# A change to a kernel

A Trainium2 kernel in raw Bass. Each change is traced through the code before it is run; then its result is given, and at the end why.

## The inputs

From the reference program:

~~~python
D_MODEL = 2048
BATCH = 1
SEQ = 256
DEPTH = 2
N_A_LAYERS = DEPTH // 2
N_B_LAYERS = DEPTH - N_A_LAYERS
HEAD_DIM = 128
ROT_DIM = HEAD_DIM // 4
ROPE_THETA = 500000.0
NORM_EPS = 1e-6
NEG_INF = -1e30
A_PATTERNS = ((128, 1), (512, 4), (2048, 16))
N_A_GROUPS = len(A_PATTERNS)
A_HEADS = 8
A_GROUP_WIDTH = A_HEADS * HEAD_DIM
A_QKV_WIDTH = N_A_GROUPS * 3 * A_GROUP_WIDTH
BAND_BLOCK = 128
B_HEADS = 8
B_QK_WIDTH = B_HEADS * 2 * HEAD_DIM
B_V_DIM = 2 * HEAD_DIM
B_V_WIDTH = B_HEADS * B_V_DIM
Q_BLOCK = 128
D_FF = 4 * D_MODEL
N_MOD = 6
kernel_name = "yoco_dilated_diffattn_adaln_trunk"
~~~

The reference program's inputs, by name, type and shape:

~~~text
x: float32 [1, 256, 2048]
c: float32 [1, 2048]
positions: int32 [1, 256]
ada_w: float32 [2, 2048, 12288]
ada_b: float32 [2, 12288]
norm_g: float32 [2, 2, 2048]
a_w_qkv: float32 [1, 2048, 9216]
a_q_gain: float32 [1, 3, 128]
a_k_gain: float32 [1, 3, 128]
a_w_o: float32 [1, 1024, 2048]
kv_ada_w: float32 [2048, 4096]
kv_ada_b: float32 [4096]
kv_norm_g: float32 [2048]
kv_w_k: float32 [2048, 2048]
kv_w_v: float32 [2048, 2048]
kv_k_gain: float32 [2, 128]
b_w_q: float32 [1, 2048, 2048]
b_q_gain: float32 [1, 2, 128]
b_lambda: float32 [1, 4, 128]
b_subln_g: float32 [1, 256]
b_w_o: float32 [1, 2048, 2048]
mlp_w1: float32 [2, 2048, 8192]
mlp_w2: float32 [2, 8192, 2048]
~~~

## The kernel

This version passes the check below. Parts that the changes do not touch are left out, as marked.

~~~python
import math
from contextlib import ExitStack
import numpy as np
import concourse.bass as bass
from concourse import mybir
P = 128
SEQ = 256
T = SEQ // P
D = 2048
KT = D // P
NC = 512
PK = 2
PIECES = KT // PK
SLOTS = 6
ADA_SLOTS = 2
# ... lines 16 to 35 left out
def dots_until(*sections):
    return (2 + max(SECTIONS.index(x) + 1 for x in sections)) * KT
# ... lines 38 to 46 left out
    def up(self, k=1):
        self.n += k
        return self.n
# ... lines 50 to 53 left out
def cols(i, size):
    return slice(i * size, (i + 1) * size)
# ... lines 56 to 72 left out
def trunk(nc, gate_rows, x_in, vecs_in, pos_in, gain_rot_in, gain_cols_in, subg_in, lamb_in, ada_in, bias_cols_in, w_in, out):
    ctx = ExitStack()
    with ctx:
# ... lines 76 to 83 left out
        with nc.sbuf_tensor("w_lo", [P, SLOTS, PK * NC], F32R) as w_lo:
            pass
        w_raw = sb("w_raw", [P, SLOTS, PK * NC])
        w_hi = sb("w_hi", [P, SLOTS, PK * NC], F32R)
        ada_raw = sb("ada_raw", [P, ADA_SLOTS, D])
        c_row = sb("c_row", [P, D])
        gate = sb("gate", [P, 4, NC])
        xs = sb("xs", [P, T, D])
        work = sb("work", [P, 2 * D])
        hT_hi = sb("hT_hi", [P, KT, T * P], F32R)
        hT_lo = sb("hT_lo", [P, KT, T * P], F32R)
        st_a = sb("st_a", [P, T * NC])
        st_b = sb("st_b", [P, T * NC])
        st_x = sb("st_x", [P, T * NC])
# ... lines 98 to 104 left out
        vec = sb("vec", [P, 6, KT])
        c_act = sb("c_act", [P, KT])
        modc = sb("modc", [P, 10, KT])
        biasc = sb("biasc", [P, GATE + GATES, KT])
# ... lines 109 to 147 left out
        with nc.sbuf_tensor("mid_hi", [P, KT, T * P], F32R) as mid_hi, \
                nc.sbuf_tensor("mid_lo", [P, KT, T * P], F32R) as mid_lo:
# ... lines 150 to 152 left out
        vv = sb("vv", [P, T, NC])
# ... lines 154 to 161 left out
        main = [[ctx.enter_context(nc.psum_tensor(f"main{p}{t}", [P, NC], F32)) for t in range(T)] for p in range(2)]
        tr = [ctx.enter_context(nc.psum_tensor(f"tr{b}", [P, NC], F32)) for b in range(2)]
        sc = ctx.enter_context(nc.psum_tensor("sc", [P, NC], F32))
        ov = ctx.enter_context(nc.psum_tensor("ov", [P, NC], F32))
        sta = st_a[:, :].rearrange("p (t n) -> p t n", t=T)
        stb = st_b[:, :].rearrange("p (t n) -> p t n", t=T)
        stx = st_x[:, :].rearrange("p (t n) -> p t n", t=T)
        gate_flat = gate[:, :, :].rearrange("p n c -> p (n c)")
# ... lines 170 to 176 left out
        raw_in = [sem(f"raw_in{s}") for s in range(SLOTS)]
        hi_done = sem("hi_done")
        lo_done = sem("lo_done")
        mm_done = sem("mm_done")
# ... lines 181 to 189 left out
        modulated = sem("modulated")
        hT_split = sem("hT_split")
# ... lines 192 to 210 left out
        def _(sp):
            n = Counts()
            def weight_piece():
                n["w"].up()
                s = (n["w"].n - 1) % SLOTS
                sp.wait_ge(mm_done, n["w"].n)
                sp.dma_start(w_raw[:, s, :], wv[n["w"].n - 1]).then_inc(raw_in[s], 16)
# ... lines 218 to 222 left out
            def gate_write(g):
                sp.wait_ge(gate_turn, g + 1)
                for q in range(4):
                    sp.dma_start(gate_parts[g, q], gate_turned[32 * q:32 * q + KT, g, :]).then_inc(gate_out, 16)
# ... lines 227 to 231 left out
            def chunk(ch, pieces=PIECES, ada=(), then={}):
                for j in range(pieces):
                    weight_piece()
                    if (ch, j) in ada:
                        ada_piece()
                    if j in then:
                        then[j]()
# ... lines 239 to 246 left out
            for j in range(PIECES):
# ... lines 248 to 252 left out
                if j == 0:
                    sp.dma_start(pos_i[:, :], pos_in).then_inc(small_in, 16)
                    sp.dma_start(st_a[:, 0:NC], lamb_in.partition_broadcast(P)).then_inc(small_in, 16)
            n["ada"].up(2 * KT)
# ... lines 257 to 281 left out
            for _ in range(2):
# ... lines 283 to 287 left out
            for c in range(3):
                sp.wait_ge(x_done, 4 + 16 + 4 + 12 + c + 1)
                sp.dma_start(rows[:, :, cols(c, NC)], xs[:, :, cols(c, NC)]).then_inc(stored, 16)
            for t in range(T):
                sp.wait_ge(*((x_half, 4), (x_done, 4 + 16 + 4 + 16))[t])
                sp.dma_start(rows[:, t, cols(3, NC)], xs[:, t, cols(3, NC)]).then_inc(stored, 16)
            sp.wait_ge(stored, 5 * 16)
        @block.tensor
        def _(pe):
# ... lines 297 to 303 left out
            def gemm(par, pairs, hi, lo, side=None, ready=None):
                claim_main(par)
                for j in range(pairs):
                    n["w"].up()
                    s = (n["w"].n - 1) % SLOTS
                    if ready:
                        ready(j)
                    pe.wait_ge(lo_done, n["w"].n)
                    for k in range(PK):
                        kt = PK * j + k
                        wc = slice(k * NC, (k + 1) * NC)
                        for t in range(T):
                            acc_ps, tc = main[par][t], slice(t * P, (t + 1) * P)
                            pe.matmul(acc_ps[:, :], hi[:, kt, tc], w_hi[:, s, wc], start=(kt == 0), stop=False)
                            pe.matmul(acc_ps[:, :], hi[:, kt, tc], w_lo[:, s, wc], start=False, stop=False)
                            last = pe.matmul(acc_ps[:, :], lo[:, kt, tc], w_hi[:, s, wc], start=False,
                                             stop=(kt == PK * pairs - 1))
                    last.then_inc(mm_done, 1)
                    for step in (side or {}).get(j, ()):
                        step()
            def piece(par, pairs, hi, lo, j, s, tiles):
                for k in range(PK):
                    kt, wc = PK * j + k, cols(k, NC)
                    for t in tiles:
                        acc_ps, tc = main[par][t], cols(t, P)
                        pe.matmul(acc_ps[:, :], hi[:, kt, tc], w_hi[:, s, wc], start=(kt == 0), stop=False)
                        pe.matmul(acc_ps[:, :], hi[:, kt, tc], w_lo[:, s, wc], start=False, stop=False)
                        last = pe.matmul(acc_ps[:, :], lo[:, kt, tc], w_hi[:, s, wc], start=False,
                                         stop=(kt == PK * pairs - 1))
                return last
            def next_piece():
                n["w"].up()
                pe.wait_ge(lo_done, n["w"].n)
                return (n["w"].n - 1) % SLOTS
            def unit(u):
# ... lines 339 to 342 left out
                for k in range(2 * PK):
                    last = pe.transpose(tr[b][:, cols(k, P)], stx[:, b, cols(k, P)], ident[:, :])
                last.then_inc(hT_full, 1)
            def gemm_leave(par, pairs, hi, lo, side=None, units=True):
                claim_main(par)
                for j in range(pairs - HOLD):
                    piece(par, pairs, hi, lo, j, next_piece(), range(T)).then_inc(mm_done, 1)
# ... lines 350 to 356 left out
                for j, s in held:
                    piece(par, pairs, hi, lo, j, s, (1,)).then_inc(mm_done, 1)
# ... lines 359 to 362 left out
            def gemm_arrive(par):
                claim_main(par)
                made = n["split"].n
                n["split"].up(2 * HOLD + PIECES - HOLD)
                held = []
                for j in range(HOLD):
                    held.append((j, next_piece()))
                    pe.wait_ge(hT_split, made + j + 1)
                    piece(par, PIECES, hT_hi, hT_lo, *held[-1], (0,))
# ... lines 372 to 374 left out
                for j, s in held:
                    pe.wait_ge(hT_split, made + HOLD + j + 1)
                    piece(par, PIECES, hT_hi, hT_lo, j, s, (1,)).then_inc(mm_done, 1)
# ... lines 378 to 381 left out
                for j in range(HOLD, PIECES):
                    s = next_piece()
                    pe.wait_ge(hT_split, made + HOLD + j + 1)
                    piece(par, PIECES, hT_hi, hT_lo, j, s, range(T)).then_inc(mm_done, 1)
# ... lines 386 to 391 left out
            def build(pairs=PIECES, source=None, modulate=True, ahead=4, between=0):
                first, made, made_split = [n["tr0"].n, n["tr1"].n], [0], n["split"].n
                n["split"].up(pairs if modulate else 0)
# ... lines 395 to 405 left out
                def ready(j):
                    if modulate:
                        pe.wait_ge(hT_split, made_split + j + 1)
# ... lines 409 to 411 left out
                for _ in range(ahead):
# ... lines 413 to 486 left out
                    claim_tr(j % 2)
                    head_claim[j] = n[f"tr{j % 2}"].n
                    if source is None:
                        pe.wait_ge(staged, n["staged"].up())
                        last = pair_transposes(j % 2, lambda k, t: stx[:, j % 2, (t * PK + k) * P:(t * PK + k + 1) * P])
                    else:
                        last = pair_transposes(j % 2, lambda k, t: source(PK * j + k, t))
                    last.then_inc(hT_full, 1)
                return step
            def first_two(pairs, early, side):
                order = [(c, j) for js in (range(early), range(early, pairs)) for c in range(2) for j in js]
                for i, (c, j) in enumerate(order):
                    if j == 0:
                        claim_main(c)
                    s = next_piece()
                    if c == 0:
                        pe.wait_ge(tr_free[j % 2], head_claim[j] + 1)
                    piece(c, pairs, hT_hi, hT_lo, j, s, range(T)).then_inc(mm_done, 1)
                    for step in side.get(i, ()):
                        step()
            qk = {3: [qk_transposes]}
            pe.sem_inc(mm_done, SLOTS)
            pe.wait_ge(consts, 2)
            pe.wait_ge(vec_in, 16)
            claim_tr(0)
            pe.transpose(tr[0][:, 0:96], cols_in[0:96, :], ident[0:96, 0:96]).then_inc(vec_full, 1)
            def spread_c():
                for q in range(4):
                    for k in range(4):
                        last = pe.matmul(c_banks[q][:, cols(k, P)], c_act[:, 4 * q + k:4 * q + k + 1].to_broadcast([P, P]),
                                         ident[:, :], start=True, stop=True)
                    last.then_inc(c_wide, 1)
            def first_transposes(j):
                claim_tr(j % 2)
                pe.wait_ge(staged, n["staged"].up())
                pair_transposes(j % 2, lambda k, t: stx[:, j % 2, (t * PK + k) * P:(t * PK + k + 1) * P]
                                ).then_inc(hT_full, 1)
            def first_piece(j, part):
                if j == 0 and part < 2:
                    claim_main(1 - part)
# ... lines 527 to 545 stand in the diff
            for j in range(2):
                first_transposes(j)
            for j in range(PIECES):
                for part in range(3):
# ... lines 550 to 555 stand in the diff
                    gemm(1, *h, side=also(attn_a(1, 1)[1], qk))
                    gemm(0, *h, side=qk)
                    gemm(1, *h)
                else:
                    gemm(1, *h, side={1: [qk_transposes], 5: [qk_transposes]})
                scores_, values_ = attn_a(0, 1)
                gemm(0, *h, side=also(scores_, qk))
                early = {}
                if last:
                    ahead = attn_a(1, 0)[0]
                    early = {5: ahead[0],
                             6: [*ahead[1], head_transposes(0), head_transposes(1)],
                             7: ahead[2]}
                gemm(1, *h, side=also(values_, qk, early))
                if not last:
                    gemm(0, *h, side=attn_a(1, 1)[0])
            for g in range(GROUPS):
                group(g, g == GROUPS - 1)
            scores_, values_ = attn_a(1, 1)
            scores_[3][0]()
            first_two(PIECES // 2, 2, {1: values_[0], 2: values_[1] + values_[2],
                                       3: [head_transposes(2), pv_pair(1, 1, 1, (1, 0))],
                                       4: [head_transposes(3)]})
            gemm(0, PIECES // 2, hT_hi, hT_lo)
            gemm_leave(1, PIECES // 2, hT_hi, hT_lo)
            def mlp(final):
                gemm_arrive(0)
                def block(last=False):
                    first = [n["tr0"].n, n["tr1"].n]
                    def hidden(par):
                        def step():
                            pe.wait_ge(read_out[par], n[f"ro{par}"].n + 1)
                            for kp in range(2):
                                claim_tr(kp)
                                pair_transposes(
                                    kp, lambda k, t: sta[:, t, (PK * kp + k) * P:(PK * kp + k + 1) * P]
                                ).then_inc(mid_full, 1)
                        return step
                    def mid_ready(j):
                        pe.wait_ge(tr_free[j % 2], first[j % 2] + j // 2 + 2)
# ... lines 596 to 606 left out
                for _ in range(3):
# ... lines 608 to 613 left out
            kept_split = n["split"].n
            n["split"].up(PIECES)
            gemm(0, *h, side=qk, ready=lambda j: pe.wait_ge(hT_split, kept_split + j + 1))
            gemm(1, *h, side=qk)
            def heads(kt, t):
                return head_out[:, kt // 2, t, (kt % 2) * P:(kt % 2 + 1) * P]
# ... lines 620 to 642 left out
        def _(act):
            n = Counts()
            def split():
                n["w"].up()
                fills, s = divmod(n["w"].n - 1, SLOTS)
                act.wait_ge(raw_in[s], 16 * (fills + 1))
                act.activation(w_hi[:, s, :], w_raw[:, s, :], ACT.Copy).then_inc(hi_done, 1)
            def chunk(pieces, side=None):
                for j in range(pieces + 1):
                    for step in (side or {}).get(j, ()):
                        step()
                    if j < pieces:
                        split()
            def ended(back):
                act.wait_ge(mm_done, n["w"].n + SLOTS - back)
# ... lines 658 to 660 left out
            def qk_stats(par, back=4, places=None):
                def step():
                    ended(back)
                    for t in range(T):
                        for m in range(MAPS):
                            i = t * MAPS + m
                            square = places[t][:, m * P:(m + 1) * P] if places else st_b[:, i * P:(i + 1) * P]
                            last = act.activation(square, main[par][t][:, m * P:(m + 1) * P],
                                                  ACT.Square, accum_out=ssq[:, i:i + 1])
                    chained(last)
                    act.activation(rms[:, :], ssq[:, :], ACT.Sqrt, bias=eps_t[:, :], scale=1.0 / HD).then_inc(rms_done, 1)
                return step
            def qk_scale(par):
                def step():
                    act.wait_ge(rstd_done, n["rstd"].up())
                    act.wait_ge(qk_full, n["qk"].n)
                    for t in range(T):
                        for m in range(MAPS):
                            i = t * MAPS + m
                            last = act.activation(sta[:, t, m * P:(m + 1) * P], main[par][t][:, m * P:(m + 1) * P],
                                                  ACT.Copy, scale=rstd[:, i:i + 1])
                    last.then_inc(scaled, 1)
                    act.wait_ge(scaled, n["scaled"].up())
                    act.sem_inc(read_out[par], 1)
                return step
            def move_tile0(dst, first, kinds=1):
                def step():
                    n["qk"].up(2)
                    act.wait_ge(qk_full, n["qk"].n - 1)
                    source = tr[0][:, :].rearrange("p (m n) -> p m n", m=MAPS)
                    for c in range(kinds):
                        last = act.activation(dst[:, c::kinds, 0:P], source[:, c::kinds, :], ACT.Copy,
                                              scale=gain_cols[:, first + c:first + c + 1])
                    last.then_inc(tr_free[0], 1)
                return step
# ... lines 696 to 720 left out
            def move_pt():
                n["pt"].up(2)
                act.wait_ge(pt_full, n["pt"].n - 1)
                act.activation(pT[:, 0, :], tr[0][:, 0:3 * P], ACT.Copy).then_inc(tr_free[0], 1)
            def sub_stats():
                act.wait_ge(ov_full, n["ov"].up())
                act.activation(st_b[:, 0:2 * HD], ov[:, 0:2 * HD], ACT.Square, accum_out=ssv[:, 0:1])
                chained(act.activation(st_b[:, 2 * HD:4 * HD], ov[:, 2 * HD:4 * HD], ACT.Square, accum_out=ssv[:, 1:2]))
                act.activation(rmsv[:, :], ssv[:, :], ACT.Sqrt, bias=eps_t[:, :],
                               scale=1.0 / (2 * HD)).then_inc(sub_rms, 1)
            def squares(c):
                if n["sq"].n:
                    act.wait_ge(x_sq, n["sq"].n)
                for t, bank in enumerate((sc, ov)):
                    last = act.activation(bank[:, :], xs[:, t, cols(c, NC)], ACT.Square, accum_out=ssx[:, t, c:c + 1])
                n["sq"].up()
                last.then_inc(x_sq, 1)
            def squares_of(c):
                def step():
                    act.wait_ge(x_done, n["x"].up())
                    squares(c)
                return step
            def root():
                act.wait_ge(x_sum, n["xs"].up())
                act.activation(rmsx[:, :], sumx[:, :], ACT.Sqrt, bias=eps_t[:, :], scale=1.0 / D).then_inc(x_rms, 1)
            def first_values():
                ended(7)
                act.activation(vv[:, 0, :], sc[:, :], ACT.Copy).then_inc(sc_free, 1)
                act.activation(vv[:, 1, :], ov[:, :], ACT.Copy).then_inc(ov_free, 1)
            def dots(count):
                act.wait_ge(ada_used, ADA_SLOTS + count)
            def high(j, sections, first=False, back=4):
                bank = tr[j % 2]
                def step():
                    if j == 0 and not first:
                        ended(back)
                    n["hT"].up()
                    act.wait_ge(hT_full, n["hT"].n)
                    source = bank[:, :]
# ... lines 760 to 765 stand in the diff
                            g_col, s_col = (modc[:, x, PK * j + k:PK * j + k + 1] for x in sections)
                            part = slice(k * T * P, (k + 1) * T * P)
                            last = act.activation(stb[:, j % 2, part], bank[:, part], ACT.Identity, bias=s_col,
                                                  scale=g_col)
                        last.then_inc(modulated, 1)
                        act.wait_ge(modulated, n["modulated"].up())
                        source = stb[:, j % 2, :]
                    act.activation(hT_hi[:, PK * j:PK * (j + 1), :].rearrange("p k n -> p (k n)"), source,
                                   ACT.Copy).then_inc(hi_part, 1)
                return step
            def kept_high(j, sections):
                def step():
                    if j == 0:
                        dots(dots_until(*sections))
                    ended(PIECES)
                    act.wait_ge(hT_split, n["modulated"].n - 1)
                    for k in range(PK):
                        kt = PK * j + k
                        g_col, s_col = (modc[:, x, kt:kt + 1] for x in sections)
                        last = act.activation(stb[:, j % 2, cols(k, T * P)], xnT[:, kt, :], ACT.Identity, bias=s_col,
                                              scale=g_col)
                    last.then_inc(modulated, 1)
                    act.wait_ge(modulated, n["modulated"].up())
                    act.activation(hT_hi[:, PK * j:PK * (j + 1), :].rearrange("p k n -> p (k n)"), stb[:, j % 2, :],
                                   ACT.Copy).then_inc(hi_part, 1)
                return step
            def stage_heads(j):
                def step():
                    act.wait_ge(den_inv, j)
                    for t in range(T):
                        for k in range(PK):
                            m = PK * j + k
                            last = act.activation(stx[:, j % 2, (t * PK + k) * P:(t * PK + k + 1) * P],
                                                  group_out[:, m, t, :], ACT.Copy, scale=rden[:, m * T + t:m * T + t + 1])
                    last.then_inc(staged, 1)
                return step
            def load_sqrt():
                act.activation(scratch_a[:, :], eps_t[:, :], ACT.Sqrt)
            def tile_root(t):
                def step():
# ... lines 806 to 808 left out
                    act.activation((sc, ov)[t][:, :], xs[:, t, cols(3, NC)], ACT.Square,
# ... lines 810 to 816 left out
            def high_unit(u, sections):
                t, quad = divmod(u, 2)
                def step():
# ... lines 820 to 822 left out
                    act.wait_ge(hT_split, n["modulated"].n - 2 * u + 2 * max(u - 1, 0))
                    for j in (2 * quad, 2 * quad + 1):
                        for k in range(PK):
                            part = cols(PK * (j % 2) + k, P)
                            g_col, s_col = (modc[:, x, PK * j + k:PK * j + k + 1] for x in sections)
                            last = act.activation(stb[:, u % 2, part], tr[u % 2][:, part], ACT.Identity, bias=s_col,
                                                  scale=g_col)
                        last.then_inc(modulated, 1)
                        act.wait_ge(modulated, n["modulated"].up())
                        act.activation(hT_hi[:, PK * j:PK * (j + 1), cols(t, P)],
                                       stb[:, u % 2, cols(j % 2, PK * P)].rearrange("p (k n) -> p k n", k=PK),
                                       ACT.Copy).then_inc(hi_part, 1)
                return step
            def arrive(before, sections):
                units = [high_unit(u, sections) for u in range(2 * T)]
                side = {2: [load_sqrt, *before, tile_root(0), units[0]], 3: [units[1], tile_root(1)], 4: units[2:4]}
                for j in range(HOLD, PIECES):
                    side[j + 1] = [high(j, sections)]
                return side
            def tables():
                act.wait_ge(lam_dot, 1)
                act.activation(lam[:, 2:4], lam[:, 0:2], ACT.Exp).then_inc(lam_exp, 1)
                act.wait_ge(trig, 1)
                for t in range(T):
                    ang = small[:, t * HALF:(t + 1) * HALF].unsqueeze(1)
                    mag = small[:, (T + t) * HALF:(T + t + 1) * HALF].unsqueeze(1)
                    maps = slice(t * MAPS, (t + 1) * MAPS)
                    act.activation(sin8[:, maps, 0, :], ang.to_broadcast([P, MAPS, HALF]), ACT.Sin, scale=-1.0)
                    act.activation(sin8[:, maps, 1, :], ang.to_broadcast([P, MAPS, HALF]), ACT.Sin)
                    last = act.activation(cos8[:, maps, :].rearrange("p m (h e) -> p (m h) e", h=2),
                                          mag.to_broadcast([P, 2 * MAPS, HALF]), ACT.Sin, bias=hpi_t[:, :], scale=-1.0)
                last.then_inc(trig_done, 1)
            act.wait_ge(eps_set, 1)
            act.activation(scratch_a[:, :], eps_t[:, :], ACT.Exp)
            act.wait_ge(vec_done, 1)
            act.activation(c_act[:, :], vec[:, V_C, :], ACT.Exp, scale=-1.0).then_inc(c_exp, 1)
            for q in range(2):
                act.wait_ge(c_wide, q + 1)
                act.activation(c_row[:, cols(q, NC)], c_banks[q][:, :], ACT.Copy).then_inc(c_spread, 1)
            act.wait_ge(x_in_done, 16)
            for c in range(4):
# ... lines 864 to 884 stand in the diff
                               8: [move_tile0(k4, GROUPS + g)]})
                if not last:
                    chunk(PIECES, {4: [values(1)], 8: [exps()]})
            for g in range(GROUPS):
                group(g, g == GROUPS - 1)
            heads = [high(j, None, back=SLOTS) for j in range(PIECES)]
            chunk(PIECES // 2, {3: heads[0:2], 4: [values(1), exps(), move_pt]})
            chunk(PIECES // 2, {2: [move_pt, stage_heads(2)], 3: [heads[2], stage_heads(3)], 4: [heads[3]]})
            for c in range(2):
                chunk(PIECES // 2, {4: [squares_of(c)]})
            def mlp(final, sections):
                chunk(PIECES, arrive([squares_of(2)], sections))
                def block(last=False):
                    def relu(par):
                        def step():
                            ended(4)
                            for t in range(T):
                                last = act.activation(sta[:, t, :], main[par][t][:, :], ACT.Relu)
                            last.then_inc(relu_done, 1)
                            act.wait_ge(relu_done, n["relu"].up())
                            for t in range(T):
                                last = act.activation(sta[:, t, :], sta[:, t, :], ACT.Square)
                            last.then_inc(read_out[par], 1)
                        return step
                    def mid(c):
                        def step():
                            for kp in range(2):
                                act.wait_ge(mid_full, n["mid"].up())
                                kt = 4 * c + PK * kp
                                act.activation(mid_hi[:, kt:kt + PK, :],
                                               tr[kp][:, :].rearrange("p (k n) -> p k n", k=PK),
                                               ACT.Copy).then_inc(hi_part, 1)
                        return step
                    for c in range(1, 4):
                        chunk(PIECES, {4: [relu(1 - c % 2)], 7: [mid(c - 1)]})
                    chunk(PIECES, {4: [relu(1)], 7: [mid(3)]})
                    for c in range(1, 4):
                        chunk(PIECES, {6: [squares_of(c - 1)]} if last and not final else None)
                    if not last:
# ... lines 924 to 926 left out
                for _ in range(2):
# ... lines 928 to 930 left out
            for ch in range(4):
                chunk(PIECES, {4: [qk_stats(1 - ch % 2)], 5: [qk_scale(1 - ch % 2)],
                               8: [move_tile0(qT[:, (ch - 1) * MAPS:ch * MAPS, :], 8, 2)]} if ch
                      else arrive([], (S_SCALE_T1, S_SHIFT_T1)))
            side = {j + 1: [kept_high(j, (S_SCALE_KV, S_SHIFT_KV))] for j in range(PIECES)}
            side[4].append(qk_stats(1, places=(sc, ov)))
            side[5].append(qk_scale(1))
            side[8].append(move_tile0(qT[:, 3 * MAPS:4 * MAPS, :], 8, 2))
            chunk(PIECES, side)
            n["ov"].up(4 * GROUPS)
            chunk(PIECES, {4: [qk_stats(0)], 5: [qk_scale(0)], 8: [move_tile0(k4, 6, 2)]})
            for u in range(1, 4):
                chunk(PIECES, {4: [values(1)], 7: [exps_of(0)], 8: [exps_of(1)]})
                chunk(PIECES, {4: [qk_stats(0), move_pt], 5: [qk_scale(0)], 6: [sub_stats],
                               8: [move_tile0(k4, 6, 2), sub_stats]})
# ... lines 946 to 951 left out
        def _(dve):
# ... lines 953 to 956 left out
            def split():
                n["w"].up()
                s = (n["w"].n - 1) % SLOTS
                dve.wait_ge(hi_done, n["w"].n)
                dve.tensor_tensor(w_lo[:, s, :], w_raw[:, s, :], w_hi[:, s, :].bitcast(F32),
                                  ALU.subtract).then_inc(lo_done, 1)
            def dot(piece, section, kt):
                out = gate_cols[:, section - GATE, kt:kt + 1] if section >= GATE else modc[:, section, kt:kt + 1]
                gain = vec[:, V_G + GAIN_OF[section], kt:kt + 1] if section in GAIN_OF else 1.0
                dve.tensor_tensor_reduce(piece, piece, c_row[:, :], gain, biasc[:, section, kt:kt + 1], ALU.mult, ALU.add,
                                         out).then_inc(ada_used, 1)
            def ada_piece():
                fills, s = divmod(n["landed"].n, ADA_SLOTS)
                i, kt = divmod(n["landed"].n, KT)
                n["landed"].up()
                dve.wait_ge(ada_in[s], 16 * (fills + 1))
                dot(ada_raw[:, s, :], SECTIONS[i], kt)
                if SECTIONS[i] >= GATE and kt == KT - 1:
                    dve.wait_ge(ada_used, ADA_SLOTS + 2 * KT + n["landed"].n)
                    g = SECTIONS[i] - GATE
                    dve.transpose(gate_turned[:, g, :], gate_cols[:, g, :]).then_inc(gate_turn, 1)
            def first_ada(j, a):
                i = FIRST_PIECES * j + a
                fills, s = divmod(i, len(ada_start))
                dve.wait_ge(ada_start_in[s], 16 * (fills + 1))
                dot(ada_start[s], (S_SHIFT_T0, S_SCALE_T0)[a // PK], PK * j + a % PK)
            def chunk(ch, pieces, side=None, ada=()):
                for j in range(pieces + 1):
                    for step in (side or {}).get(j, ()):
                        step()
                    if j < pieces:
                        split()
                        if (ch, j) in ada:
                            ada_piece()
# ... lines 991 to 1035 left out
            def negate_max(head):
                def step():
                    dve.wait_ge(sc_free, n["sc"].n + 1)
                    dve.tensor_scalar(neg8[:, cols(head, 4)], m8[:, cols(head, 4)], -1.0, None,
# ... lines 1040 to 1048 left out
            def merged():
                settled()
                dve.sem_inc(den_inv, 1)
# ... lines 1052 to 1066 left out
            def mix(h):
                def step():
                    dve.wait_ge(p_done, n["p"].up(2))
                    chained(dve.reciprocal(r8[:, cols(h, 4)], d8[:, cols(h, 4)]))
                    r = r8[:, cols(h, 4)].rearrange("p (c t) -> p c t", t=T)
# ... lines 1072 to 1093 left out
            def low(j, source, done):
                dve.tensor_tensor(hT_lo[:, PK * j:PK * (j + 1), :].rearrange("p k n -> p (k n)"), source,
                                  hT_hi[:, PK * j:PK * (j + 1), :].rearrange("p k n -> p (k n)").bitcast(F32),
                                  ALU.subtract).then_inc(done, 1)
            def pair(j, keep=False):
                def step():
# ... lines 1100 to 1102 left out
                    low(j, stb[:, j % 2, :], hT_split)
# ... lines 1104 to 1107 left out
            def keep_unit(u):
                t, quad = divmod(u, 2)
                def step():
                    dve.tensor_copy(xnT[:, cols(quad, 2 * PK), cols(t, P)],
                                    tr[u % 2][:, :].rearrange("p (k n) -> p k n", n=P)).then_inc(tr_free[u % 2], 1)
                return step
            def kept_low(j):
                def step():
                    dve.wait_ge(hi_part, n["hi"].up())
                    low(j, stb[:, j % 2, :], hT_split)
# ... lines 1118 to 1138 left out
            def stage_unit(u):
                t, quad = divmod(u, 2)
                def step():
                    dve.wait_ge(hT_full, n["hT"].n + u - 1)
                    dve.tensor_scalar(stx[:, u % 2, :], xs[:, t, cols(quad, NC)], rstdx[:, t:t + 1], None,
                                      ALU.mult).then_inc(staged_v, 1)
                return step
            def low_unit(u, keep):
                t, quad = divmod(u, 2)
                def step():
                    for j in (2 * quad, 2 * quad + 1):
# ... lines 1150 to 1152 left out
                        part = hT_hi[:, PK * j:PK * (j + 1), cols(t, P)]
                        dve.tensor_tensor(hT_lo[:, PK * j:PK * (j + 1), cols(t, P)],
                                          stb[:, u % 2, cols(j % 2, PK * P)].rearrange("p (k n) -> p k n", k=PK),
                                          part.bitcast(F32), ALU.subtract).then_inc(hT_split, 1)
                return step
            def leave(t, back=0):
                def step():
# ... lines 1160 to 1164 left out
                    scaled_y = dve.tensor_tensor(sta[:, t, :], main[1][t][:, :], gate[:, 3, :], ALU.mult)
                    chained(scaled_y)
                    if t == 1:
                        dve.sem_inc(read_out[1], 1)
                    xc = xs[:, t, cols(3, NC)]
# ... lines 1170 to 1189 left out
            def ended(back):
                dve.wait_ge(mm_done, n["w"].n + SLOTS - back)
            def update(c, back=4, fresh=False):
                def step():
                    ended(back)
                    if fresh:
                        dve.wait_ge(gate_in, n["gate"].up(16))
                    settled()
                    for t in range(T):
                        last = dve.tensor_tensor(stb[:, t, :], main[c % 2][t][:, :], gate[:, c, :], ALU.mult)
                    last.then_inc(read_out[c % 2], 1)
                    settled()
                    for t in range(T):
                        xc = xs[:, t, cols(c, NC)]
                        last = dve.tensor_tensor(xc, xc, stb[:, t, :], ALU.add)
                    last.then_inc(x_done, 1)
                return step
            dve.sem_inc(ada_used, ADA_SLOTS)
            for done in tr_free:
                dve.sem_inc(done, 1)
# ... lines 1210 to 1220 left out
            dve.sem_inc(vec_done, 1)
# ... lines 1222 to 1231 left out
            for section, g in GAIN_OF.items():
                last = dve.scalar_tensor_tensor(out=biasc[:, section, :], in0=biasc[:, section, :], scalar=1.0,
                                                in1=vec[:, V_G + g, :], op0=ALU.add, op1=ALU.mult)
            chained(last)
            for q in range(2, 4):
                dve.wait_ge(c_wide, q + 1)
                dve.tensor_copy(c_row[:, cols(q, NC)], c_banks[q][:, :]).then_inc(c_spread, 1)
            dve.wait_ge(c_spread, 4)
            for free in read_out:
                dve.sem_inc(free, 1)
            def angles():
                dve.wait_ge(small_in, 16 * 2)
                lm = st_a[:, 0:NC].rearrange("p (a b) -> p a b", a=4)
                dve.tensor_tensor_reduce(gate_flat[:, 0:P], lm[:, 0, :], lm[:, 1, :], 1.0, 0.0, ALU.mult, ALU.add, lam[:, 0:1])
                dve.tensor_tensor_reduce(gate_flat[:, P:2 * P], lm[:, 2, :], lm[:, 3, :], 1.0, 0.0, ALU.mult, ALU.add,
                                         lam[:, 1:2]).then_inc(lam_dot, 1)
                chained(dve.tensor_copy(pos_f[:, :], pos_i[:, :]))
                ang, mag = small[:, 0:T * HALF], small[:, T * HALF:2 * T * HALF]
                for t in range(T):
                    last = dve.tensor_scalar(ang[:, t * HALF:(t + 1) * HALF], inv_freq[:, :], pos_f[:, t:t + 1], None, ALU.mult)
                chained(last)
                magic = 1.5 * 2.0 ** 23
                chained(dve.tensor_scalar(turns[:, :], ang, 1.0 / (2 * math.pi), magic, ALU.mult, ALU.add))
                chained(dve.tensor_scalar(turns[:, :], turns[:, :], -magic, None, ALU.add))
                c1 = 6.28125
                c2 = round((2 * math.pi - c1) * 2 ** 20) / 2 ** 20
                for part in (c1, c2, 2 * math.pi - c1 - c2):
                    chained(dve.scalar_tensor_tensor(out=ang, in0=turns[:, :], scalar=-part, in1=ang, op0=ALU.mult,
                                                     op1=ALU.add))
                chained(dve.tensor_scalar(ang, ang, 3.1415925, -3.1415925, ALU.min, ALU.max))
                chained(dve.tensor_scalar(mag, ang, -1.0, None, ALU.mult))
                dve.tensor_tensor(mag, mag, ang, ALU.max).then_inc(trig, 1)
            for j in range(PIECES):
                first_ada(j, 0)
                if j == 0:
                    sum_x()
                else:
                    pair(j - 1)()
                first_ada(j, 1)
# ... lines 1271 to 1280 stand in the diff
                    dve.wait_ge(lam_exp, 1)
# ... lines 1282 to 1287 stand in the diff
                def step():
                    settled()
                    dve.reciprocal(rden[:, quad * 8:(quad + 1) * 8], den[:, quad, :]).then_inc(den_inv, 1)
                return step
            def group(g, last):
                sc4 = [mask_scores(m, masks[:, g, :]) for m in range(MAPS)]
                def qkv_chunk(c, side):
                    chunk((g, c), PIECES, side, ADA_QKV)
                if g:
                    qkv_chunk(0, {4: [move_pt, invert_rms], 5: [rope(g), merge(1, 0)], 6: [move_pt],
                                  7: [merge(1, 1)], 8: [move_tile1(q4, g)]})
                    qkv_chunk(1, {4: [invert_rms], 5: [rope(GROUPS + g)], 8: [move_tile1(k4, GROUPS + g)]})
                    qkv_chunk(2, {})
                else:
                    qkv_chunk(2, {3: [invert_rms], 4: [rope(g)], 5: [move_tile1(q4, g), invert_rms],
                                  6: [rope(GROUPS + g)], 8: [move_tile1(k4, GROUPS + g)]})
                qkv_chunk(3, {4: [invert_rms, sc4[0]], 5: [rope(g), sc4[1]], 6: [sc4[2]], 7: [sc4[3]],
                              8: [move_tile1(q4, g), running_max(0)]})
                qkv_chunk(4, {4: [move_pt, invert_rms], 5: [rope(GROUPS + g), merge(0, 0)], 6: [move_pt],
                              7: [merge(0, 1)], 8: [move_tile1(k4, GROUPS + g), *([invert_den(0)] if last else [])]})
                if not last:
                    qkv_chunk(5, {4: [sc4[0]], 5: [sc4[1]], 6: [sc4[2]], 7: [sc4[3]], 8: [running_max(1)]})
            dve.wait_ge(consts, 3)
            dve.wait_ge(gain_in, 16 * 3)
            for g in range(GROUPS - 1):
                group(g, False)
            group(GROUPS - 1, True)
            sc4 = [mask_scores(m, masks[:, GROUPS - 1, :]) for m in range(MAPS)]
            lows = [low_of_heads(j) for j in range(PIECES)]
            def all_exps():
                dve.wait_ge(p_done, 2 * MAPS * GROUPS)
            chunk(0, PIECES // 2, {1: [sc4[0]], 2: [sc4[1]], 3: [sc4[2], *lows[0:2]],
                                   4: [sc4[3], running_max(1), all_exps, den_update, move_pt]})
            chunk(1, PIECES // 2, {1: [merge(1, 0, False), merged, move_pt],
                                   2: [merge(1, 1, False), merged, lows[2]], 4: [lows[3]]})
            chunk(2, PIECES // 2, {1: [ada_piece], 2: [update(0, fresh=True)], 3: [ada_piece], 4: [update(1)]})
            chunk(3, PIECES // 2, {4: [update(2)]}, ADA_WO)
            def mlp(ada, first_ada):
                chunk(0, PIECES, arrive(soon=bool(ada)))
                def mid(c):
                    def step():
                        for kp in range(2):
                            dve.wait_ge(mid_full, n["mid"].up())
                            dve.wait_ge(hi_part, n["hi"].up())
                            kt = 4 * c + PK * kp
                            dve.tensor_tensor(mid_lo[:, kt:kt + PK, :],
                                              tr[kp][:, :].rearrange("p (k n) -> p k n", k=PK),
                                              mid_hi[:, kt:kt + PK, :].bitcast(F32),
# ... lines 1336 to 1380 left out
        def _(pool):
# ... lines 1382 to 1426 left out
            def arrive(updates):
                for t in range(T):
# ... lines 1429 to 1431 left out
                    pool.tensor_scalar(stx[:, 1, :], xs[:, t, cols(1, NC)], rstdx[:, t:t + 1], 1.0, ALU.mult,
# ... lines 1433 to 1438 left out
def kernel(**inputs):
# ... lines 1440 to 1442 left out
    def section(name, s):
        w, b = (f["kv_ada_w"], f["kv_ada_b"]) if name == "kv" else (f["ada_w"][name], f["ada_b"][name])
        return w[:, cols(s, D)], b[cols(s, D)]
    order = [section(*a) for a in ((0, 0), (0, 1), (0, 3), (0, 4), (0, 2), (0, 5), (1, 0), (1, 1), ("kv", 0), ("kv", 1),
                                   (1, 2), (1, 4), (1, 3), (1, 5))]
    ada = [w for w, _ in order]
    ada[10:12] = [ada[11], ada[10]]
    by_column = [w.T.reshape(KT, P, D) for w in ada]
    first = np.stack([w.reshape(PIECES, PK, P, D) for w in by_column[0:2]], axis=1)
    bias = [b for _, b in order]
    bias_cols = np.stack([b.reshape(KT, P) for b in (*bias[0:4], *bias[6:10], bias[12], bias[11], bias[4], bias[5],
                                                     bias[10], bias[13])])
    def pieces(w):
        k, m = w.shape
        return w.reshape(k // (PK * P), PK, P, m // NC, NC).transpose(3, 0, 2, 1, 4).reshape(-1, PK * NC)
    def first_two(rows, early):
        w = rows.reshape(4, -1, P, PK * NC)
        two = [w[c, js] for js in (slice(0, early), slice(early, None)) for c in range(2)]
        return np.concatenate([*two, *w[2:4]]).reshape(-1, PK * NC)
    qkv = f["a_w_qkv"][0].reshape(D, GROUPS, 3, 2, NC)
# ... lines 1463 to 1467 left out
    stream[0:3] = [np.stack([w.reshape(PIECES, P, PK * NC) for w in stream[0:3]], axis=1).reshape(-1, PK * NC)]
    stream.append(first_two(pieces(f["a_w_o"][0]), 2))
    for layer in range(LAYERS):
        if layer:
            stream.append(pieces(f["b_w_q"][0]))
            for u in range(4):
                stream += [pieces(f["kv_w_k"][:, cols(u, NC)]), pieces(f["kv_w_v"][:, cols(u, NC)])]
            stream.append(first_two(pieces(f["b_w_o"][0]), 6))
        for b in range(4):
            stream += [pieces(f["mlp_w1"][layer][:, cols(b, D)]), pieces(f["mlp_w2"][layer][cols(b, D)])]
# ... lines 1478 to 1501 left out
~~~

## The check

Each version is built for the chip and then run in the instruction-level simulator with its race detector on. The run must end, and the outputs must be finite and agree with the reference within bounds. A version can fail by a data race, a semaphore race, a deadlock, NaN or inf, wrong values, a read of memory that it has not written, or a refusal by the build. The simulator fills memory that was never written with NaN and refuses most reads of bytes that still belong to an earlier tile.

## Change 1, to the kernel above

~~~diff
--- before.py
+++ after.py
@@ -527,19 +527,15 @@
                 if j == 0 and part == 2:
                     pe.wait_ge(x_sq, 4)
                 if part == 0:
-                    pe.wait_ge(hT_split, n["split"].up())
+                    pe.wait_ge(modulated, j + 1)
+                fills, s = divmod(n["w"].n, SLOTS)
                 n["w"].up()
-                s = (n["w"].n - 1) % SLOTS
-                pe.wait_ge(lo_done, n["w"].n)
+                pe.wait_ge(raw_in[s], 16 * (fills + 1))
                 banks = (main[1], main[0], (sc, ov))[part]
-                for kt in range(PK * j, PK * (j + 1)):
-                    wc = cols(kt % PK, NC)
+                for k in range(PK):
                     for t in range(T):
-                        tc = cols(t, P)
-                        pe.matmul(banks[t][:, :], hT_hi[:, kt, tc], w_hi[:, s, wc], start=(kt == 0), stop=False)
-                        pe.matmul(banks[t][:, :], hT_hi[:, kt, tc], w_lo[:, s, wc], start=False, stop=False)
-                        last = pe.matmul(banks[t][:, :], hT_lo[:, kt, tc], w_hi[:, s, wc], start=False,
-                                         stop=(kt == KT - 1))
+                        last = pe.matmul(banks[t][:, :], stb[:, j % 2, cols(k * T + t, P)], w_raw[:, s, cols(k, NC)],
+                                         start=(j == 0 and k == 0), stop=(j == PIECES - 1 and k == PK - 1))
                 last.then_inc(mm_done, 1)
             pe.wait_ge(c_ready, 1)
             spread_c()
@@ -550,6 +546,7 @@
                     first_piece(j, part)
                 if j + 2 < PIECES:
                     first_transposes(j + 2)
+            n["split"].up(PIECES)
             h = (PIECES, hT_hi, hT_lo)
             def group(g, last):
                 if g:
@@ -760,6 +757,8 @@
                     if sections:
                         if first:
                             dots(FIRST_PIECES * (j + 1))
+                            if j >= 2:
+                                act.wait_ge(mm_done, SLOTS + 3 * (j - 1))
                         if n["modulated"].n >= 2:
                             act.wait_ge(hT_split, n["modulated"].n - 1)
                         for k in range(PK):
@@ -864,21 +863,22 @@
                 squares(c)
             root()
             q4, k4 = qT[:, 0:MAPS, :], kT[:, :, :]
+            act.sem_inc(hi_done, 3 * PIECES)
+            n["w"].up(3 * PIECES)
             for j in range(PIECES):
-                for _ in range(3):
-                    split()
                 high(j, (S_SCALE_T0, S_SHIFT_T0), True)()
                 if j == 1:
                     tables()
             act.wait_ge(gain_in, 16 * 3)
             act.activation(scratch_a[:, :], eps_t[:, :], ACT.Sqrt)
+            unread = (gate[:, 0, :], gate[:, 1, :])
             def group(g, last):
                 if g:
                     chunk(PIECES, {4: [qk_stats(0), move_pt], 5: [qk_scale(0)], 6: [move_pt], 8: [move_tile0(q4, g)]})
                     chunk(PIECES, {4: [qk_stats(1)], 5: [qk_scale(1)], 8: [move_tile0(k4, GROUPS + g)]})
                     chunk(PIECES, {4: [values(0)]})
                 else:
-                    chunk(PIECES, {3: [qk_stats(1, 5), qk_scale(1)], 5: [move_tile0(q4, g), qk_stats(0, 6)],
+                    chunk(PIECES, {3: [qk_stats(1, 5, unread), qk_scale(1)], 5: [move_tile0(q4, g), qk_stats(0, 6, unread)],
                                    6: [qk_scale(0)], 7: [first_values], 8: [move_tile0(k4, GROUPS + g)]})
                 chunk(PIECES, {4: [qk_stats(1)], 5: [qk_scale(1)], 8: [move_tile0(q4, g), exps()]})
                 chunk(PIECES, {4: [qk_stats(0), move_pt], 5: [qk_scale(0)], 6: [move_pt],
@@ -1271,10 +1271,7 @@
                 if j == 0:
                     x_recip()
                 first_ada(j, 2)
-                split()
                 first_ada(j, 3)
-                for _ in range(2):
-                    split()
                 if j == 0:
                     angles()
                 if j == 2:
@@ -1282,6 +1279,8 @@
                     chained(dve.tensor_tensor(lam[:, 4:5], lam[:, 3:4], lam[:, 2:3], ALU.subtract))
                     chained(dve.tensor_scalar(lam[:, 5:6], lam[:, 4:5], -LAM_INIT, None, ALU.add))
             pair(PIECES - 1)()
+            dve.sem_inc(lo_done, 3 * PIECES)
+            n["w"].up(3 * PIECES)
             n["hT"].up(PIECES + PIECES // 2)
             q4, k4 = qT[:, 0:MAPS, :], kT[:, :, :]
             def invert_den(quad):
~~~

### Trace

1. Hunks in the diff's order.
- `first_piece`: waits `modulated` in place of `hT_split`, and `raw_in[s]` in place of `lo_done`. It issues one matmul per (k, t) from `stb` and `w_raw` in place of three from hT and `w_hi`/`w_lo`. Banks main[1], main[0], (sc, ov) stay.
- After the loop: `n["split"].up(PIECES)` on PE.
- `high`, first only: for j >= 2 a wait on `mm_done`.
- ACT: 24 splits removed; `hi_done` raised by 24, `n["w"]` by 24.
- ACT group 0: squares go to `gate` rows 0 and 1 instead of `st_b`.
- DVE: three splits per j removed (two hunks' worth with the last one).
- DVE after `pair(PIECES - 1)()`: `lo_done` raised by 24, `n["w"]` by 24.

2. Operands. Is the plain matmul legal and laid out correctly? `st_b` and `w_raw` come from `sb` without a dtype, where the split operands name F32R. `spread_c` already multiplies through `c_act` and `ident` from the same kind of storage. The moving slice `w_raw[:, s, cols(k, NC)]` is 512 columns, and the output is 512 fp32 values, one 2 KiB bank, as the Trainium skill's PSUM page allows. `high` writes `part = slice(k * T * P, (k + 1) * T * P)` of `stb[:, j % 2]`; PE reads `cols(k * T + t, P)`. For k=1, t=1 that is 384:512, within part 256:512 and at tile 1. Layout matches.

3. Accumulation. Per bank t, `start` is set only at j=0, k=0 and `stop` only at j=7, k=1. Each part has two banks of its own, so no start clears another group's bits. Sixteen k-tiles add up in each bank, over the full K of 2048. Replacing the three-term split by fp32 operands drops no term.

4. Weight slots. First trip: `n["w"].n` = 0 gives fills 0, slot 0, wait `raw_in[0]` >= 16. Piece 7: divmod(6, 6) gives fills 1, slot 0, wait 32. Piece 24: divmod(23, 6) = (3, 5), wait 64. SP refills after `sp.wait_ge(mm_done, n["w"].n)`; piece 7 needs `mm_done` 7, which is SLOTS + 1, so piece 1 is finished. A second DMA on one `raw_in` is therefore never in flight with the first, and the shared-semaphore hazard of the Trainium skill's DMA page does not arise.

5. Counters after the skipped splits. The next ACT split is piece 25: divmod(24, 6) = (4, 0), wait `raw_in[0]` >= 80, which is the fifth fill. It raises `hi_done` from 24 to 25; DVE waits 25; the subtraction raises `lo_done` from 24 to 25; PE waits 25. Each semaphore has one incrementing engine, so the early bulk increments cannot satisfy a wait for 25 without a real split.

6. `w_lo` is opened and closed just before `w_raw`, at 24 KiB each, so the two presumably share bytes. Could a later subtraction overwrite raw data that PE still reads? Piece 25 in slot 0 is loaded only after `mm_done` >= 25, when piece 19, the last raw reader of slot 0, is done. The DVE write follows that load through `raw_in` and `hi_done`. Slot 5: piece 30 follows piece 24 likewise. No overlap.

7. `stb` read after write: `modulated` rises once per `high(j)`, after the k loop, so `modulated` >= j + 1 covers block j. Parts 1 and 2 follow on PE's queue.

8. `stb` overwrite: `high(2)` waits `mm_done` >= 6 + 3, so pieces 1 to 3 (j=0) are complete. `high(7)` waits 6 + 18, so pieces through j=5 are complete, and block 7 reuses block 5's half. DVE's reading is still guarded by the kept `hT_split` wait. Deadlock? PE issues the three pieces of j before `first_transposes(j + 2)`, and those pieces need only `high(j)`. Weights for j need pieces only through j-2. No cycle; `tables()` needs `angles`, which DVE reaches at j=0.

9. The removed `hT_split` wait. Group 0's `gemm(1, *h, ...)` has no `ready`; does anything order it behind the last `low`? It waits `lo_done` >= 25. That increment belongs to DVE's split 25, queued behind `pair(PIECES - 1)()`, and VectorE is a strict FIFO. The `low` in the pair waited for ACT's `hi_part`, the pattern `kept_low` prints, so `hT_hi` is covered as well, although lines 1100 to 1102 are left out. `n["split"].up(PIECES)` keeps PE's later counts at 8, matching the eight `low` increments.

10. Group 0 squares. At side step 3, ACT has n = 27 and `ended(5)` waits 28, so 22 pieces are done: piece 22 is j=7, part 0, main[1] complete. At step 5, n = 29 and `ended(6)` gives 29: piece 23, main[0]. Pieces 23 and 24 may then still read `stb[:, 1]`, and writing `st_b` there would race; the new `places` avoid it. `gate[:, 0, :]` is 512 wide and MAPS * P is 512.

11. Is `gate` free? DVE's `angles` writes `gate_flat[:, 0:P]` and `[:, P:2 * P]`; the second carries `lam_dot`, which `tables()` waited for at j=1. The gate load must follow its computed section, which stands behind two further sections of 16 `ada_piece` dots in SECTIONS order as `order` suggests. By then DVE has passed `invert_rms`, which follows ACT's squares. The load lines themselves are left out. `update` reads only after `gate_in`.

12. Another writer of `st_b` in the window of pieces 23 and 24: `qk_scale` writes `sta`, and `first_values` writes `vv` after `ended(7)` at n = 31, value 30, piece 24. `rope` is left out, so its scratch cannot be checked. The next `qk_stats(1)` into `st_b` has a far later `mm_done` wait.

13. Weighing: nothing fails in the printed lines. The riskiest new access is PE's read of `stb`, closed by `act.wait_ge(mm_done, SLOTS + 3 * (j - 1))` and the `unread` places; the dropped hT wait is closed by `lo_done` at 25. The residue is the unseen scratch of `rope` and of `gate`. The forecast is a pass.

Verdict before the run: it passes the check (chance of passing: 82 in 100).

### Result

The version passed the check. It also gave the right result on a Trainium2 chip.

## Why change 1 passed

A near version failed with a data race:

~~~text
RaceCondition: Single-core race (core 0)
WRITE(st_b) without proper synchronization with prior op READ(st_b) which is PE instruction #142, but this WRITE is only synchronized with PE instructions through #137.
Prior Instruction I-2345 :  PE Matmult wait:S[raw_in5]>=64 out=[dt.float32@sc_set:[[512, 128], [1, 512]]] in=[dt.float32@w_raw_set+5120:[[6144, 128], [1, 512]], dt.float32@st_b_set+512:[[1024, 128], [1, 128]]] start_tensor_calc=False stop_tensor_calc=False tile_size=(128, 128) tile_position=(0, 0) 
[cut]
~~~

From that version to this one:

~~~diff
--- before.py
+++ after.py
@@ -872,4 +872,5 @@
             act.wait_ge(gain_in, 16 * 3)
             act.activation(scratch_a[:, :], eps_t[:, :], ACT.Sqrt)
+            unread = (gate[:, 0, :], gate[:, 1, :])
             def group(g, last):
                 if g:
@@ -878,5 +879,5 @@
                     chunk(PIECES, {4: [values(0)]})
                 else:
-                    chunk(PIECES, {3: [lambda: act.wait_ge(hT_split, PIECES), qk_stats(1, 5), qk_scale(1)], 5: [move_tile0(q4, g), qk_stats(0, 6)],
+                    chunk(PIECES, {3: [qk_stats(1, 5, unread), qk_scale(1)], 5: [move_tile0(q4, g), qk_stats(0, 6, unread)],
                                    6: [qk_scale(0)], 7: [first_values], 8: [move_tile0(k4, GROUPS + g)]})
                 chunk(PIECES, {4: [qk_stats(1)], 5: [qk_scale(1)], 8: [move_tile0(q4, g), exps()]})
~~~

The easiest place to break is the scratch of group 0's RMS squares. PE now reads `stb` directly, and ACT's first `qk_stats` may begin before the last reads end. There `n["w"].n` is 27, so `ended(5)` waits `mm_done` >= 28, which is 22 pieces. Pieces 23 and 24, parts 1 and 2 of j = 7, may still read `stb[:, 1]`.

The line that keeps this right is `unread = (gate[:, 0, :], gate[:, 1, :])`, passed to both `qk_stats` calls of group 0's first chunk.

The near version squared into `st_b`. Its message names PE #142: a wait of `raw_in5` >= 64 is piece 24, `st_b_set+512` is half 1 at k = 0, t = 0, and the output is `sc`. At four matmuls a piece, #137 ends piece 22, exactly what `ended(5)` covers. The racing write is likely the square at `i` = 4, which begins at element 512. That version's added `act.wait_ge(hT_split, PIECES)` orders ACT behind DVE's `low`, not behind PE.

The deciding rule comes from the message and the code: a write must be ordered after every earlier reader, PE included. Reuse of `stb` inside the loop is held by `act.wait_ge(mm_done, SLOTS + 3 * (j - 1))`.

The trace in hindsight. The forecast was right; step 10 decided it, and its 28 matches #137.

Step 10, "Pieces 23 and 24 may then still read", placed after `ended(6)`: that value, 29, already completes piece 23. Both are open only after `ended(5)`; piece 24 alone after `ended(6)`.

Step 8, "those pieces need only `high(j)`": part 2 of j = 0 also waits `x_sq` 4, and parts 0 and 1 of j = 0 call `claim_main`. The wait on `raw_in` is covered by the step's next sentence, on the weights.

Step 1, "two hunks' worth": the DVE splits all leave in one hunk.

Step 6's shared bytes, step 11's gate-load order and step 12's `rope` scratch rested on left-out lines or a guess. The pass settles steps 11 and 12 for the simulator; the chip gave the right result.

To carry over. When a matmul starts reading a staging buffer that later serves as scratch, check that the first scratch write's wait counts the last matmul reading it. A wait on another engine's reader does not cover PE unless that reader is itself ordered behind PE's last read.
